# A change to a kernel

A Trainium2 kernel in Tile. Each change is traced through the code before it is run; then its result is given, and at the end why.

## The inputs

From the reference program:

~~~python
D_MODEL = 1024
BATCH = 1
SEQ = 1024
DEPTH = 1
CTX_LEN = 256
GRID_W = 64
RET_HEADS = 4
RET_DK = 128
RET_DV = 128
RET_QK = RET_HEADS * RET_DK
RET_V = RET_HEADS * RET_DV
DIFF_HEADS = 4
DIFF_HD = 64
DIFF_DV = 2 * DIFF_HD
DIFF_QK = DIFF_HEADS * 2 * DIFF_HD
DIFF_V = DIFF_HEADS * DIFF_DV
MIX_WIDTH = RET_V + DIFF_V
IN_COLS = 2 * RET_QK + 2 * RET_V + 2 * DIFF_QK + DIFF_V
D_FF = 2816
CONV_WIDTH = 3
CHUNK = 128
Q_BLOCK = 128
ROPE_BASE = 10000.0
EPS = 1e-6
GN_EPS = 1e-5
N_MOD = 6
kernel_name = "hybrid_retention_diffattn_dit_layer"
_drawn_inputs = setup_inputs
def setup_inputs(seed: int = 0) -> dict:
    key = jax.random.key(seed)
    ks = jax.random.split(key, 20)
    f32 = jnp.float32
    D = D_MODEL
    a = 5.0 + jnp.arange(RET_HEADS, dtype=f32)
    base_logit = jnp.log(2.0 ** a - 1.0)
    return {
        "x": jax.random.normal(ks[0], (BATCH, SEQ, D), f32),
        "c": jax.random.normal(ks[1], (BATCH, D), f32),
        "ctx": jax.random.normal(ks[2], (BATCH, CTX_LEN, D), f32),
        "c_ctx": jax.random.normal(ks[3], (D,), f32),
        "w_mod": jax.random.normal(ks[4], (DEPTH, D, N_MOD * D), f32) * (0.5 * D ** -0.5),
        "b_mod": jax.random.normal(ks[5], (DEPTH, N_MOD * D), f32) * 0.02,
        "norm1_g": 1.0 + 0.02 * jax.random.normal(ks[6], (DEPTH, D), f32),
        "w_in": jax.random.normal(ks[7], (DEPTH, D, IN_COLS), f32) * D ** -0.5,
        "ret_decay_logit": base_logit[None, None, :] + 0.1 * jax.random.normal(ks[8], (DEPTH, 2, RET_HEADS), f32),
        "ret_gn_g": 1.0 + 0.02 * jax.random.normal(ks[9], (DEPTH, 2, RET_V), f32),
        "diff_lambda": 0.1 * jax.random.normal(ks[10], (DEPTH, 4, DIFF_HD), f32),
        "diff_subln_g": 1.0 + 0.02 * jax.random.normal(ks[11], (DEPTH, DIFF_V), f32),
        "w_out": jax.random.normal(ks[12], (DEPTH, MIX_WIDTH, D), f32) * MIX_WIDTH ** -0.5,
        "norm2_g": 1.0 + 0.02 * jax.random.normal(ks[13], (DEPTH, D), f32),
        "w_up": jax.random.normal(ks[14], (DEPTH, D, 2 * D_FF), f32) * D ** -0.5,
        "conv_w": jax.random.normal(ks[15], (DEPTH, CONV_WIDTH, 2 * D_FF), f32) * CONV_WIDTH ** -0.5,
        "conv_b": 0.02 * jax.random.normal(ks[16], (DEPTH, 2 * D_FF), f32),
        "w_down": jax.random.normal(ks[17], (DEPTH, D_FF, D), f32) * D_FF ** -0.5,
        "final_g": 1.0 + 0.02 * jax.random.normal(ks[18], (D,), f32),
    }
def setup_inputs(seed=0):
    import zlib
    import numpy as np
    out = dict(_drawn_inputs(seed))
    spreads = {}
    factors = {'norm1_g': 6.214,
     'ret_gn_g': 8.0,
     'diff_lambda': 5.072,
     'diff_subln_g': 8.0,
     'norm2_g': 8.0,
     'conv_b': 8.0,
     'final_g': 2.903}
    for name, (base, spread) in spreads.items():
        noise = np.random.default_rng([zlib.crc32(name.encode()), seed]).standard_normal(out[name].shape)
        drawn = base * np.exp(spread * noise) if base else spread * noise
        out[name] = __import__('jax').numpy.asarray(drawn.astype(out[name].dtype))
    for name, factor in factors.items():
        out[name] = (out[name] * factor).astype(out[name].dtype)
    return out
~~~

## The kernel

This version passes the check below. Parts that the changes do not touch are left out, as marked.

~~~python
import itertools
from contextlib import ExitStack, nullcontext
import concourse.bass as bass
import concourse.tile as tile
from concourse import mybir
from concourse._compat import with_exitstack
F32 = mybir.dt.float32
F32R = mybir.dt.float32r
BF16 = mybir.dt.bfloat16
AF = mybir.ActivationFunctionType
ALU = mybir.AluOpType
AX = mybir.AxisListType
PSUM = bass.MemoryType.PSUM
DRAM = bass.MemoryType.DRAM
P = 128
D = 1024
KD = D // P
L = 1024
NT = L // P
# ... lines 20 to 23 left out
H = 4
DFF = 2816
NF = DFF // P
EPS = 1e-6
# ... lines 28 to 56 left out
OPS = dict(S="scores", M="least", E="exp", R="ratio", C="combine", T="turn", K="turned", V="values", O="out", Q="square", f="rstd", n="norm", Y="final", h="high", l="low")
TAU = dict(S0=0.6383, M0=1.1607, E0=1.3358, S1=0.0000, M1=0.2496, E1=0.5394, R=1.5264, C=1.9075, T0=2.7282, K0=2.9894, T1=2.0034, K1=2.3845, T2=2.5020, K2=2.8031, V0=3.2166, V1=3.3979, V2=3.4379, O=3.5960, Q=3.7453, f=4.1465, n=4.3243, Y=4.9985, h=5.1177, l=5.1770)
FORCE = (mybir.EngineType.PE, mybir.EngineType.DVE, mybir.EngineType.Activation, mybir.EngineType.SP)
def r32(ap):
    return ap.bitcast(F32)
@with_exitstack
def kernel_body(
# ... lines 64 to 74 left out
    w_out: bass.AP,
# ... lines 76 to 78 left out
):
    nc = tc.nc
    mm = nc.tensor.matmul
    kp = ctx.enter_context(tc.tile_pool(name="kp", bufs=1))
    edge = ctx.enter_context(tc.tile_pool(name="edge", bufs=1, side="right"))
    dr = ctx.enter_context(tc.tile_pool(name="dr", bufs=1, space=DRAM))
# ... lines 85 to 87 left out
        nc.vector.memset(pool.tile([P, n // 4], F32, name="pad", bufs=1), 0.0)
    pad(kp, 96)
    pad(edge, 224)
    ident = kp.tile([P, P], F32, name="ident")
    nc.sync.dma_start(out=ident, in_=consts[:, K_ID : K_ID + P])
    mhalf = kp.tile([P, 32], F32, name="mhalf")
    nc.vector.memset(mhalf, -0.5)
    ones = kp.tile([P, P], F32, name="ones")
# ... lines 96 to 102 stand in the diff
            if ins.engine not in engines:
                continue
            if ins.engine in last:
                tc.add_manual_dep(ins, last[ins.engine].name, mybir.DependencyInfo(mybir.DependencyClass.NoSync, mybir.DependencyReason.DATA), reason="order")
            last[ins.engine] = ins
    def passes(ps, lt, rt, first, last, more=False):
        lh, ll = lt
        rh, rl = rt
# ... lines 111 to 113 left out
    rqk_d = [dr.tile([P, NT, 4, P], F32, name=f"rqk{h}") for h in range(H)]
    kvg_d = [dr.tile([P, H, 4, 2, P], F32, name=f"kvg{g}") for g in range(NKT // 2)]
    ROW_KB, ROW_V, ROW_G, ROW_KF = 0, 1, 2, (3, 2)
    g1_d = dr.tile([P, D], F32, name="g1d")
    g2_d = dr.tile([P, D], F32, name="g2d")
    dq_d = [dr.tile([2, 64, 2, L], F32, name=f"dq{h}") for h in range(H)]
    dk_d = [dr.tile([2, 64, 2, LK], F32, name=f"dk{h}") for h in range(H)]
    dv_d = dr.tile([LK, 512], F32, name="dvd")
    x1_d = [dr.tile([P, D], F32, name=f"x1d{t}") for t in range(NT)]
    M = NF // 2
# ... lines 124 to 131 stand in the diff
    aload = ctx.enter_context(ExitStack())
    with ExitStack() as p1:
        pctx = p1.enter_context(ExitStack())
        late = p1.enter_context(ExitStack())
        wr = late.enter_context(tc.tile_pool(name="wr", bufs=2, side="right"))
        raws = ExitStack()
        xr = raws.enter_context(tc.tile_pool(name="xr", bufs=1, side="right"))
        hp = p1.enter_context(tc.tile_pool(name="hp", bufs=1))
        psl = p1.enter_context(ExitStack())
        psx = p1.enter_context(ExitStack())
        ps_a = psl.enter_context(tc.tile_pool(name="psa1", bufs=2, space=PSUM))
        pst = psx.enter_context(tc.tile_pool(name="pst1", bufs=3, space=PSUM))
        ps_b = psx.enter_context(tc.tile_pool(name="psb1", bufs=3, space=PSUM, side="right"))
        mm_tiles = [itertools.cycle([ps_a] * 2 + [ps_b] * 3)]
        def mm_tile(name):
            return next(mm_tiles[0]).tile([P, 512], F32, name=name, tag="mm")
# ... lines 148 to 158 left out
        n_slices = itertools.count()
        def slice_load(src):
            n = next(n_slices)
            raw = raw_pools[n % len(raw_pools)]().tile([P, 2, 512], F32, name="raw")
            nc.sync.dma_start(out=raw, in_=src)
            pool = slice_pools[n % len(slice_pools)]()
            whi = pool.tile([P, 2, 512], F32R, name="whi")
            wlo = pool.tile([P, 2, 512], F32R, name="wlo")
            return raw, whi, wlo
        def split_slice(raw, whi, wlo):
            nc.scalar.copy(whi, raw)
            nc.vector.tensor_tensor(out=wlo, in0=raw, in1=r32(whi), op=ALU.subtract)
        def stream_parts(b):
            sl = []
            def load():
                kk = len(sl)
                sl.append(slice_load(w_in[b][:, 2 * kk : 2 * kk + 2, :]))
                return sl[-1]
            def get(k, c0, c1):
                return tuple(t[:, k % 2, c0:c1] for t in sl[k // 2][1:])
            return get, load
        def stream_block(b):
            get, load = stream_parts(b)
            for _ in range(KD // 2):
                split_slice(*load())
# ... lines 184 to 192 left out
        def load_kvg(h, g, nm, r0, n, bufs=3):
# ... lines 194 to 200 left out
        def state_step(dst, prev, pu, h, d):
            if prev is None:
                nc.vector.tensor_copy(dst, pu)
            else:
                nc.vector.scalar_tensor_tensor(out=dst, in0=prev, scalar=cd[:, d * H + h : d * H + h + 1], in1=pu, op0=ALU.mult, op1=ALU.add)
# ... lines 206 to 212 left out
        class Step:
            def __init__(self, n):
# ... lines 215 to 217 left out
                qk = qks.pop(n)
# ... lines 219 to 222 left out
            def first_state(self):
# ... lines 224 to 228 left out
                for c in range(NTC):
                    dst = rt.tile([P, P], F32, name="Sf")
                    state_step(dst, prev, pu[:, c, :], self.h, 0)
                    prev = dst
# ... lines 233 to 238 left out
            def output(self):
# ... lines 240 to 249 left out
                rsqrt(self.ss, self.ss, 1.0, GN_EPS * P, 2)
# ... lines 251 to 255 left out
            def gate(self):
# ... lines 257 to 260 left out
                self.pool_ins = nc.gpsimd.tensor_tensor(out=self.y, in0=self.y, in1=self.sg, op=ALU.mult).ins
            def turn(self):
# ... lines 263 to 266 left out
                if self.t >= 4:
# ... lines 268 to 270 left out
                    if c == P:
                        nc.sync.dma_start(out=yr_d[1][:, self.h, o : o + 2 * P], in_=steps["out"][:, 0, :])
# ... lines 273 to 277 left out
                nc.vector.tensor_tensor(out=lo, in0=pt, in1=r32(hi), op=ALU.subtract)
                if c == P:
                    nc.sync.dma_start(out=yr_d[0][:, self.h, :, o : o + 2 * P], in_=r32(steps["out"]))
        steps, qks, kvgs = {}, {}, {}
        Sbs = []
        def states_before():
# ... lines 284 to 286 left out
            def ask():
                if pairs:
                    waiting.append(load_kvg(*pairs.pop(0), "b", ROW_KB, 2, bufs=5))
# ... lines 290 to 292 left out
        def states_after(seq, waiting, ask):
            kv = ahead = prev = Sb = None
            for h, c in seq + [(None, None)]:
                cur = ahead
                if c is not None:
                    if c % 2:
                        kv = waiting.pop(0)
                        ask()
                    ahead = h, c, kv[:, 0, c % 2, :], kv[:, 1, c % 2, :]
                if cur is not None:
# ... lines 303 to 305 left out
                    if cc == 1:
                        prev = None
                        Sb = sb.tile([P, NT, P], F32, name="Sb") if hc < H - 1 else rt.tile([P, NT, P], F32, name="Sb", bufs=1)
                        Sbs.append(Sb)
                    dst = rt.tile([P, P], F32, name="S0", tag="Sf") if cc == 1 else Sb[:, NT - 1 if cc == 0 else cc - 3, :]
                    state_step(dst, prev, pu, hc, 1)
                    prev = dst
                if c is not None:
                    yield
        def context_keys(h):
            steps["ctx"] = load_kvg(h, 0, "c", ROW_V, 2, 1)
        def outputs():
            n_steps = H * NT
            for n in range(-2, n_steps + 4):
# ... lines 320 to 325 left out
                yield
                if 0 <= n < n_steps:
                    steps[n].output()
                yield
# ... lines 330 to 337 left out
                yield
        side = {"g": iter(()), "rate": 0.0, "due": 0.0}
        def tick():
            side["due"] += side["rate"]
            while side["due"] >= 1.0:
                side["due"] -= 1.0
                next(side["g"], None)
# ... lines 345 to 355 left out
        def store_to(dst, func=AF.Copy, scale=1.0, c0=0, center=False):
            def fin(t, pt):
                st = ev.tile([P, 4, P], F32, name="st", bufs=3)
                nc.scalar.activation(st.rearrange("p h e -> p (h e)"), pt, func, scale=scale)
                if center:
# ... lines 361 to 363 left out
                    nc.vector.tensor_tensor(out=st, in0=st, in1=mu.unsqueeze(2).to_broadcast([P, 4, P]), op=ALU.subtract)
                nc.sync.dma_start(out=dst(c0 + t), in_=st)
# ... lines 366 to 376 left out
        def split_store(src, dst):
            n = src.shape[-1]
            hl = er.tile([P, 2, 512], F32R, name="xhl")
            nc.scalar.copy(hl[:, 0, :n], src)
            nc.vector.tensor_tensor(out=hl[:, 1, :n], in0=src, in1=r32(hl[:, 0, :n]), op=ALU.subtract)
            newest["sp"] = nc.sync.dma_start(out=dst.rearrange("m p a l -> (m p) a l"), in_=r32(hl[:, :, :n])).ins
        def rotated(pt, dst, rtab, blk, scale, col0, h, hf):
# ... lines 384 to 392 left out
            newest["dve"] = nc.vector.tensor_tensor(out=xa, in0=xa, in1=xb, op=ALU.add).ins
            c0 = col0 + hf * 512
            if blk == 32:
                split_store(xa, dst[h][:, :, :, c0 : c0 + 512])
            else:
                newest["sp"] = nc.sync.dma_start(out=dst[h][:, 4 * hf : 4 * hf + 4, :], in_=xa.rearrange("p (t l) -> p t l", l=P)).ins
# ... lines 399 to 408 left out
        def transposed(wget, dst, rtab, blk, scale, col0, order, nat=False, also=None):
# ... lines 410 to 456 left out
        def modulated2(i):
            acc = maccs.pop(i)
            if i in (0, 3):
                dst = g1_d if i == 0 else g2_d
# ... lines 461 to 479 left out
        with ExitStack() as p0:
            xp = p0.enter_context(tc.tile_pool(name="xp", bufs=1))
# ... lines 482 to 537 left out
            wget, load = stream_parts(2)
# ... lines 539 to 558 left out
            def second_half():
                rows = [xs[t] for t in range(4, 8)]
                for d in range(KD):
                    modulate(rows, d, 0, hT[0][1][:, d, :], hT[1][1][:, d, :])
                    yield
            def spare(n):
# ... lines 565 to 567 left out
            def context_rows():
                raws.close()
                cp = pctx.enter_context(tc.tile_pool(name="cp", bufs=1, side="right", reuse_waits="tile"))
                cT.extend(cp.tile([P, KD, LC], F32R, name=f"cT{a}") for a in range(2))
                for t, xt in enumerate(xc):
                    normalize(xt, t)
                    yield
                for d in range(KD):
                    modulate(xc, d, 1, cT[0][:, d, :], cT[1][:, d, :])
                    yield
# ... lines 578 to 582 left out
            raw, whi, wlo = load()
            for d in range(1, 4):
                weights(d)
            spare(SPARE[0])
# ... lines 587 to 609 left out
            nc.scalar.copy(whi[:, 0, :], raw[:, 0, :])
# ... lines 611 to 613 left out
            nc.scalar.copy(whi[:, 1, :], raw[:, 1, :])
            feature_high(0)
            nc.vector.tensor_tensor(out=wlo[:, 0, :], in0=raw[:, 0, :], in1=r32(whi[:, 0, :]), op=ALU.subtract)
# ... lines 617 to 619 left out
            spare(SPARE[1])
            for t in (2, 3):
                turned_to(t, 1, dve)
            nc.vector.tensor_tensor(out=wlo[:, 1, :], in0=raw[:, 1, :], in1=r32(whi[:, 1, :]), op=ALU.subtract)
            in_order(start)
            slices = {1: load()}
            for t in range(4, 8):
                row(t)
            part = [pool.tile([P, 512], F32, name="pn", tag="mm") for pool in (ps_a, ps_a, ps_b, ps_b)]
            xc, halves2, n_pinned = [], second_half(), None
            squared = {1: (None, 4, 5), 2: (6, None, None), 3: (7, None, None)}
            for d in range(KD):
                sq = squared.get(d, (None,) * 3)
                if d < KD - 1:
# ... lines 634 to 636 left out
                    if d in (0, 2):
                        slices[2 + d // 2] = load()
                    rw = row_out(d + 1)
                if d == 4:
                    n_pinned = len(nc.cur_bb.bb.instructions)
                    for t in range(NTC):
                        xc.append(xp.tile([P, D], F32, name=f"xc{t}"))
# ... lines 644 to 647 left out
                if d < KD - 1:
# ... lines 649 to 660 left out
                    if d in (0, 2, 4):
                        split_slice(*slices.pop(1 + d // 2))
                    for t in {2: (4, 5), 3: (6, 7)}.get(d, ()):
                        scaled1(xs[t], 2 + t)
                for t in range(1, 4):
                    value(d, t)
                    if d > 3 and t < 3:
                        next(halves2, None)
# ... lines 669 to 676 left out
        er = p1.enter_context(tc.tile_pool(name="er", bufs=2, reuse_waits="tile"))
        rp = p1.enter_context(tc.tile_pool(name="rp", bufs=1, reuse_waits="tile"))
        rc = late.enter_context(tc.tile_pool(name="rc", bufs=1, reuse_waits="tile"))
# ... lines 680 to 685 left out
        m2p = m2c.enter_context(tc.tile_pool(name="m2p", bufs=1, reuse_waits="tile"))
        raw_pools.append(lambda: m2p)
        slice_pools.append(lambda: m2p)
# ... lines 689 to 702 left out
        with tc.tile_pool(name="rc0", bufs=1) as r0:
# ... lines 704 to 707 left out
            for dst, c0, n in ((dec, K_REL, H * 2 * P), (qd, K_Q, H * 2 * P), (mk, K_M, 2 * P)):
                nc.sync.dma_start(out=dst, in_=consts[:, c0 : c0 + n].rearrange("p (h d l) -> p h d l", d=2, l=P) if dst is not mk else consts[:, c0 : c0 + n].rearrange("p (d l) -> p d l", d=2))
# ... lines 710 to 716 left out
            nc.vector.tensor_scalar(out=nlam, in0=ls[:, 1:2], scalar1=ls[:, 0:1], scalar2=LAMBDA_INIT, op0=ALU.subtract, op1=ALU.subtract)
# ... lines 718 to 752 left out
        raw_pools.pop()
        slice_pools.pop()
# ... lines 755 to 757 left out
        sb = rtx.enter_context(tc.tile_pool(name="sb", bufs=H - 1, side="right", reuse_waits="tile"))
        rt = rtx.enter_context(tc.tile_pool(name="rt", bufs=2, side="right", reuse_waits="tile"))
# ... lines 760 to 769 left out
        mm_tiles[0] = itertools.cycle([ps_a])
# ... lines 771 to 775 left out
        def loads(name, bufs=1, **kw):
            return aload.enter_context(tc.tile_pool(name=name, bufs=bufs, side="right", reuse_waits="tile", **kw))
        aq0, ak0, av, aq1, al = (loads(*args) for args in (("aq0",), ("ak0",), ("av", 2), ("aq1",), ("al", 2)))
        ak = [ak0]
        first_aT = ExitStack()
        at0 = first_aT.enter_context(tc.tile_pool(name="at0", bufs=2, side="right", reuse_waits="tile"))
        pss = {m: loads(f"pss{m}", space=PSUM) for m in (1, 0)}
        n_units = NT * H
        units = {}
        class Unit:
# ... lines 786 to 832 left out
            def rstd(self):
                nc.vector.scalar_tensor_tensor(out=self.ss, in0=self.e, scalar=EPS * P, in1=self.ss, op0=ALU.mult, op1=ALU.add)
                self.pool_ins = nc.gpsimd.tensor_tensor(out=self.ss, in0=self.ss, in1=mhalf[:, :1], op=ALU.pow)
            def norm(self):
                nc.scalar.activation(self.o, self.o, AF.Copy, scale=self.ss)
            def final(self):
                self.y = yraw("y12" if self.qt < 4 else "y22", self.h)[:, self.qt % 4 * P : (self.qt % 4 + 1) * P]
                self.py = psa.tile([P, P], F32, name="pty", tag="s", bufs=2)
                nc.tensor.transpose(self.py, self.o, ident)
            def high(self):
                nc.scalar.activation(self.y, self.py, AF.Copy, scale=self.gain)
            def low(self):
# ... lines 845 to 855 stand in the diff
        cur = {}
        def load(i):
            h, qt = divmod(i, NT)
            ms = ((1, 2), (0, 1)) if i == 0 else ((0, 2),)
            behind = iter(FIRST_LOADS if i == 0 else ())
            def spaced():
                n = next(behind, None)
                return nullcontext() if n is None else tc.issue_after(steps[n].pool_ins)
            if qt == 0:
                cur["k"] = ak[h % 2].tile([P, 2, LK], F32R, name="ks")
            if qt % 4 == 0:
                cur["q"] = (aq0, aq1)[qt // 4].tile([P, 2, 2, 4 * P], F32R, name="qhl")
            if qt % 4 == 0:
                for a in range(2):
                    with spaced():
                        nc.gpsimd.dma_start(out=cur["q"][a * 64 : (a + 1) * 64], in_=dq_d[h].rearrange("m p a l -> p a m l")[:, :, :, qt * P : (qt + 4) * P])
            if qt == 0:
                for m0, m1 in ms:
                    for a in range(2):
                        with spaced():
                            nc.gpsimd.dma_start(out=cur["k"][a * 64 : (a + 1) * 64, m0:m1], in_=dk_d[h].rearrange("m p a l -> p a m l")[:, a, m0:m1])
            if qt == 0:
                cur["v"] = av.tile([P, NKT, P], F32, name="va")
                nc.gpsimd.dma_start(out=cur["v"], in_=dv_d[:, h * P : (h + 1) * P].rearrange("(c p) e -> p c e", p=P))
            return dict(cur)
        warm = al.tile([P, 64], F32, name="warm", bufs=1)
        nc.scalar.activation(warm[:, 0:1], nlam, AF.Exp)
        fore = [load(i) for i in range(3)]
        for i in range(3):
            units[i] = Unit(i)
            vars(units[i]).update(fore[i])
        def begin(i, *todo):
            for op in todo:
                units[i].run(op)
                begun.add((i, op))
        class LastQueries:
# ... lines 892 to 912 left out
            def low(self):
                nc.vector.tensor_tensor(out=self.hl[:, 1, :], in0=self.xa, in1=r32(self.hl[:, 0, :]), op=ALU.subtract)
            def store(self):
                c0 = self.hf * 512
                nc.sync.dma_start(out=dq_d[self.h][:, :, :, c0 : c0 + 512].rearrange("m p a l -> (m p) a l"), in_=r32(self.hl))
            def copied(self):
                nc.scalar.activation(self.xa, self.pt, AF.Copy, scale=-DIFF_SCALE)
            def rotated_on_gpsimd(self):
# ... lines 921 to 924 left out
                for o, a, b, op in (
# ... lines 926 to 929 left out
                    (self.hl[:, 1, :], self.xa, r32(self.hl[:, 0, :]), ALU.subtract),
                ):
                    done.append(nc.gpsimd.tensor_tensor(out=o, in0=a, in1=b, op=op).ins)
# ... lines 933 to 943 left out
        begin(0, "R", "C")
# ... lines 945 to 956 left out
        qb.products(6, KD)
        qb.copied()
        begin(2, "E1", "S0")
        in_order(start, FORCE[:3])
        last_sum = qb.rotated_on_gpsimd()
        qb.store()
        psl.close()
# ... lines 964 to 970 stand in the diff
        return [op_tile(tag, k, f"{name}{k}") for k in range(4)]
    PLACES = dict(s2=0, s3=2, y12=4, y22=6)
    raw_tiles = {}
    def yraw(n, k):
        key = n, k // 2
        if key not in raw_tiles:
            raw_tiles[key] = opp.tile([P, 2, 512], F32, name=f"{n}{k // 2}", tag=f"r{PLACES[n] + k // 2}")
        return raw_tiles[key][:, k % 2, :]
# ... lines 979 to 992 stand in the diff
            op(o[:, 0, :], a, b, f)
            yield
            op(raw, a, b, f)
# ... lines 996 to 1041 stand in the diff
        at = p2.enter_context(tc.tile_pool(name="at", bufs=2, reuse_waits="tile"))
        psa = p2.enter_context(tc.tile_pool(name="psa", bufs=1, space=PSUM, reuse_waits="tile"))
        start = len(nc.cur_bb.bb.instructions)
        order = sorted(TAU.items(), key=lambda it: it[1] % 1.0)
        for n in range(n_units + 8):
            if 2 < n < n_units:
                units[n] = Unit(n)
                vars(units[n]).update(fore[n])
            for op, t in order:
# ... lines 1051 to 1060 stand in the diff
            if n + 3 < n_units:
                with tc.issue_after(units[n - 5].pool_ins.ins) if n >= 5 else nullcontext():
                    fore.append(load(n + 3))
# ... lines 1064 to 1070 stand in the diff
    wst = ctx_r.enter_context(tc.tile_pool(name="wst", bufs=2, side="right"))
    wop = ctx_r.enter_context(tc.tile_pool(name="wop", bufs=6, side="right"))
    def split_op(src):
        hi = wop.tile([P, 4, P], F32R, name="whi")
        lo = wop.tile([P, 4, P], F32R, name="wlo")
        nc.scalar.copy(hi, src)
        nc.vector.tensor_tensor(out=lo, in0=src, in1=r32(hi), op=ALU.subtract)
        return hi, lo
    def raw_load(name, src, pool=None):
        o = (pool or wst).tile([P, KD, P], F32, name=name)
        nc.sync.dma_start(out=o, in_=src)
# ... lines 1082 to 1089 left out
    rwp = rawp.enter_context(tc.tile_pool(name="rwp", bufs=1, side="right"))
    x1lS = ExitStack()
    x1lp = x1lS.enter_context(tc.tile_pool(name="x1l", bufs=1, side="right"))
    xo = x1lS.enter_context(tc.tile_pool(name="xo", bufs=1, side="right"))
    x1 = [(x1lp if t < 4 else x1hp).tile([P, D], F32, name=f"x1_{t}") for t in range(NT)]
    raw0 = rwp.tile([P, KD, 512], F32, name="raw0")
    sm2 = rwp.tile([P, 64], F32, name="sm2")
    for t in range(NT):
        nc.sync.dma_start(out=x1[t], in_=x[t * P : (t + 1) * P, :])
    def norm2(t):
# ... lines 1100 to 1107 stand in the diff
            nc.tensor.transpose(pt[:, i * P : (i + 1) * P], x1[4 * hf + i][:, d * P : (d + 1) * P], ident)
        if on_act:
            nc.scalar.activation(raw, pt, AF.Identity, scale=m2[:, 1, d : d + 1], bias=m2[:, 0, d : d + 1])
        else:
            nc.vector.tensor_scalar(out=raw, in0=pt, scalar1=m2[:, 1, d : d + 1], scalar2=m2[:, 0, d : d + 1], op0=ALU.mult, op1=ALU.add)
    def split_to(src, tt, c):
        nc.scalar.copy(tt[c][:, 0, :], src)
        nc.vector.tensor_tensor(out=tt[c][:, 1, :], in0=src, in1=r32(tt[c][:, 0, :]), op=ALU.subtract)
    def turned0():
        for d in range(KD):
            turned(0, d, raw0[:, d, :], d % 2 == 0)
            split_to(raw0[:, d, :], (B11, B21)[d // 4], d % 4)
            yield
# ... lines 1121 to 1124 left out
    def sums_in_place(a, b):
        a1, a2, b1, b2 = a[:, 0:4, :], a[:, 4:8, :], b[:, 0:4, :], b[:, 4:8, :]
        nc.gpsimd.tensor_tensor(out=b1, in0=b1, in1=b2, op=ALU.add)
        nc.gpsimd.tensor_tensor(out=a1, in0=b1, in1=a1, op=ALU.subtract)
        nc.gpsimd.tensor_tensor(out=a2, in0=a2, in1=a1, op=ALU.subtract)
    C = 512
    left, right = slice(0, C), slice(C, D)
    with ExitStack() as p3:
        psr = p3.enter_context(tc.tile_pool(name="psr", bufs=1, space=PSUM, side="right", reuse_waits="tile"))
        pso = p3.enter_context(tc.tile_pool(name="pso", bufs=1, space=PSUM, reuse_waits="tile"))
        def others(name):
            return [(psr if r < 2 else pso).tile([P, C], F32, name=f"{name}{r}", tag=f"o{r}") for r in range(4)]
        def out_product(ps, r, y, w, first):
            rs = slice(r * P, (r + 1) * P)
            for k in range(4):
                passes(ps, (y[k][:, 0, rs], y[k][:, 1, rs]), (w[k][:, 0, :], w[k][:, 1, :]), first and k == 0, k == 3, not first)
                tick()
        def to_x1(t, cols, ps):
            nc.vector.tensor_tensor(out=x1[t][:, cols], in0=ps, in1=x1[t][:, cols], op=ALU.add)
        def split_into(o, src):
            nc.scalar.copy(o[:, 0, :], src)
            nc.vector.tensor_tensor(out=o[:, 1, :], in0=src, in1=r32(o[:, 0, :]), op=ALU.subtract)
        def c_ops(n):
            o = [wst.tile([P, 2, C], F32R, name=n, tag=("wra", "wrb")[k % 2]) for k in range(4)]
# ... lines 1149 to 1159 stand in the diff
                nc.sync.dma_start(out=o[k], in_=wt_d[n][k])
            return o
        def split_all(tag, name, srcs):
            o = op_tiles(tag, name)
# ... lines 1164 to 1176 stand in the diff
        other = others("os")
# ... lines 1178 to 1187 stand in the diff
        other = others("of")
        for r in range(4):
            out_product(other[r], r, s1o, t1o, True)
# ... lines 1191 to 1203 stand in the diff
        beside(turned0(), 0.5, -3.0)
        for r in range(4):
            out_product(chain[r], r, s3o, t3o, False)
            to_x1(4 + r, right, chain[r])
# ... lines 1208 to 1219 stand in the diff
    cmb = ctx_t.enter_context(tc.tile_pool(name="cmb", bufs=1, reuse_waits="tile"))
    psA = ctx_r.enter_context(tc.tile_pool(name="psA", bufs=4, space=PSUM, reuse_waits="tile"))
    psB = ctx_r.enter_context(tc.tile_pool(name="psB", bufs=2, space=PSUM, reuse_waits="tile"))
# ... lines 1223 to 1229 stand in the diff
        def less(o, a, b):
            nc.vector.tensor_tensor(out=o, in0=a, in1=b, op=ALU.subtract)
        for c in range(4):
            r12 = tmpT.tile([P, 512], F32, name="r12", bufs=2)
            turned(1, c, r12, True)
            b11 = raw0[:, c, :]
            less(b11, r12, b11)
            yield
            r22 = tmpT.tile([P, 512], F32, name="r22")
            turned(1, c + 4, r22, True)
            split_to(b11, T1, c)
            split_to(r22, B22, c)
            less(r12, r22, r12)
            less(b11, r22, b11)
            split_to(r12, T3, c)
            yield
        for c in range(4):
            b11, b21 = raw0[:, c, :], raw0[:, c + 4, :]
            split_to(b11, T2, c)
            less(b21, b21, b11)
            split_to(b21, T4, c)
            yield
    def bank(name, pool=None):
        return (next(bank_cycle) if pool is None else pool).tile([P, 512], F32, name=name, tag="bank")
    def first_sum(chain, second):
        ua = cmb.tile([P, L], F32, name="ua", bufs=2)
        nc.scalar.copy(ua[:, :512], chain)
        nc.vector.tensor_tensor(out=ua[:, :512], in0=second, in1=ua[:, :512], op=ALU.add)
        return ua
    def combined(j):
        a, b = raws.pop(0)
        a1, a2, b1, b2 = a[:, 0:4, :], a[:, 4:8, :], b[:, 0:4, :], b[:, 4:8, :]
        if j < NSUM:
            s3 = cmb.tile([P, 4, P], F32, name="cmb", bufs=3)
            nc.gpsimd.tensor_tensor(out=s3, in0=b2, in1=a1, op=ALU.subtract)
            return dict(p3=a2, p4=b2, p5=b1, p6=a1, p7=s3)
        s1, s2, s3 = [cmb.tile([P, 4, P], F32, name="cmb", bufs=3) for _ in range(3)]
        nc.gpsimd.tensor_tensor(out=s1, in0=b1, in1=b2, op=ALU.add)
        nc.gpsimd.tensor_tensor(out=s2, in0=s1, in1=a1, op=ALU.subtract)
        nc.gpsimd.tensor_tensor(out=s3, in0=a1, in1=b1, op=ALU.subtract)
        nc.gpsimd.tensor_tensor(out=b1, in0=a2, in1=s2, op=ALU.subtract)
        return dict(p1=a1, p2=a2, p3=b1, p4=b2, p5=s1, p6=s2, p7=s3)
    chain, second, first, fifth, third = {}, {}, {}, {}, {}
# ... lines 1273 to 1277 left out
    for j in range(NPRE):
        chain[j] = bank("chain", psA)
        product(chain[j], early[j][0], B11, True)
        second[j] = bank("second", psB)
        product(second[j], early[j][1], B21, True)
        if j < 2:
            split_ahead += [split_op(ops[i][("p5", "p3")[j]]) for i in range(NSUM)]
            first[j] = first_sum(chain[j], second[j])
    pstS.close()
    psC = ctx_r.enter_context(tc.tile_pool(name="psC", bufs=2, space=PSUM, side="right"))
    for j, pool in enumerate((psA, psC)):
        fifth[j] = bank("fifth", pool)
        product(fifth[j], split_ahead[j], T1, True)
    for j, pool in enumerate((psB, psC)):
        third[j] = bank("third", pool)
        product(third[j], split_ahead[NSUM + j], B22, True)
# ... lines 1294 to 1296 left out
    bank_cycle = itertools.cycle([psC] * 2 + [psB] * 2 + [psA] * 4)
    with ExitStack() as p4:
        up = p4.enter_context(tc.tile_pool(name="up", bufs=2, side="right", reuse_waits="tile"))
# ... lines 1300 to 1309 left out
        third_b = p4.enter_context(tc.tile_pool(name="third_b", bufs=1, side="right", reuse_waits="tile"))
        raws.append(up_load(NSUM))
        held = {}
        def down_operands(j, g):
# ... lines 1314 to 1317 left out
            if not odd:
                s34 = up.tile([P, 2, 512], F32, name="s34", bufs=1)
                nc.vector.tensor_tensor(out=s34[:, 0, :], in0=lo, in1=hi, op=ALU.subtract)
# ... lines 1321 to 1325 left out
            nc.vector.tensor_tensor(out=s21[:, 0, :], in0=s21[:, 1, :], in1=held["lo"], op=ALU.subtract)
            eng.dma_start(out=a_d[1][m], in_=s21)
            nc.vector.tensor_tensor(out=held["s34"][:, 1, :], in0=lo, in1=s21[:, 0, :], op=ALU.subtract)
            eng.dma_start(out=a_d[2][m], in_=held["s34"])
        class Block:
            def __init__(self, j):
# ... lines 1332 to 1334 left out
                if j < NPRE:
                    self.chain = chain[j]
                if j in first:
                    self.ua, self.third, self.fifth = first[j], third[j], fifth[j]
            def split(self, *ps):
                for p in ps:
                    self.halves[p] = split_op(self.ops[p])
            def op(self, p):
                if p not in self.halves:
                    self.split(p)
                return self.halves.pop(p)
            def begin(self):
                j = self.j
                if j >= NPRE:
                    self.chain, second[j] = bank("chain"), bank("second")
                    product(self.chain, self.op("p1"), B11, True)
                    product(second[j], self.op("p2"), B21, True)
                if j not in first:
                    self.ua = first_sum(self.chain, second[j])
                self.ub = up.tile([P, L], F32, name="ub")
            def sixth(self):
                product(self.chain, self.op("p6"), T2, False)
            def sixth_out(self):
                return nc.scalar.copy(self.ua[:, 512:], self.chain).ins
# ... lines 1359 to 1363 left out
            def fifth_new(self):
                self.third = self.fifth = bank("third")
                product(self.third, self.op("p5"), T1, True)
            def seventh(self):
                product(self.chain, self.op("p7"), T3, False)
            def seventh_out(self):
                nc.scalar.copy(self.ub[:, 512:], self.chain)
                nc.vector.tensor_tensor(out=self.ub[:, 512:], in0=self.fifth, in1=self.ub[:, 512:], op=ALU.add)
            def fourth(self):
                product(self.chain, self.op("p4"), T4, False)
            def fourth_out(self):
                nc.scalar.copy(self.ub[:, :512], self.chain)
            def middle(self, other):
                self.sixth()
                copied = self.sixth_out()
                if self.j == 3:
                    with tc.issue_after(copied):
                        other.left_middle()
                    other.left_sides()
                with tc.issue_after(copied) if self.j < 6 else nullcontext():
                    other.right_middle()
                    other.silu()
                other.right_sides()
                other.multiplied()
# ... lines 1388 to 1390 left out
            def end(self):
                product(self.third, self.op("p3"), B22, False)
# ... lines 1393 to 1411 left out
        raws.append(up_load(NSUM + 1))
# ... lines 1413 to 1416 left out
        b0.split("p6")
        b1.split("p6")
        b0.sixth()
        b0.split("p7", "p4")
# ... lines 1421 to 1423 left out
        b1.split("p7", "p4")
# ... lines 1425 to 1433 left out
        b2.ua = first_sum(b2.chain, second[2])
        b2.split("p6")
# ... lines 1436 to 1439 left out
        b2.split("p5", "p7")
        b3 = Block(3)
        b3.split("p1")
# ... lines 1443 to 1446 left out
        b3.split("p2")
# ... lines 1448 to 1461 left out
        for j in range(3, NF):
            if j + 1 < NF:
                raws.append(up_load(j + 1))
# ... lines 1465 to 1475 left out
        def split1(src):
            hi, lo = split_op(src.rearrange("p (a b) -> p a b", b=P))
# ... lines 1478 to 1483 left out
        for m in range(2):
            pa = flat(raw_load("wra", a_d[0][m].rearrange("p c (a b) -> p (c a) b", b=P)))
            pb = wst.tile([P, KD, P], F32, name="wrb")
            for r in range(2):
                nc.sync.dma_start(out=pb[:, 4 * r : 4 * r + 4, :], in_=w_down[2 * m + r][:, :C].rearrange("p (a b) -> p a b", b=P))
            pb = flat(pb)
            for i, cc in enumerate((c1, c2)):
                step(cc, split1(pa[:, i * C : (i + 1) * C]), split1(pb[:, i * C : (i + 1) * C]), m == 0, False)
# ... lines 1492 to 1498 left out
    with ExitStack() as p5:
        dop = p5.enter_context(tc.tile_pool(name="dop", bufs=2, side="right", reuse_waits="tile"))
        fin = p5.enter_context(tc.tile_pool(name="fin", bufs=1, side="right", reuse_waits="tile"))
        wres = p5.enter_context(tc.tile_pool(name="wres", bufs=1, reuse_waits="tile"))
        slots = itertools.cycle(("wra", "wrb"))
        def a_pair(i, m, n=2, alone=False):
            raw = raw_load(next(slots), a_d[i][m].rearrange("p c (a b) -> p (c a) b", b=P)) if n == 2 else wst.tile([P, KD, P], F32, name=next(slots))
            if n == 1:
                nc.sync.dma_start(out=raw[:, 0:4, :], in_=a_d[i][m][:, 0, :].rearrange("p (a b) -> p a b", b=P))
            raw = flat(raw)[:, : n * C]
            if alone:
                return [split1(raw[:, c * C : (c + 1) * C]) for c in range(n)]
# ... lines 1511 to 1520 left out
        W = {}
# ... lines 1522 to 1545 left out
        def add_to(pd, r, c):
            for t in range(4):
                dst = acc[4 * r + t][:, halves[c]]
# ... lines 1549 to 1553 left out
        def gated(t, c, src=None, xt=None):
            if xt is None:
                xt = x1_half(t, c)
            dst = acc[t][:, halves[c]]
# ... lines 1558 to 1568 left out
        def scaled(t, c0, c1_):
# ... lines 1570 to 1575 left out
        for m in range(M):
            s2, s1 = a_pair(1, m)
            t1 = split1(W[m, 0, 0])
# ... lines 1579 to 1590 left out
        for m in range(M):
            s3, s4 = a_pair(2, m)
# ... lines 1593 to 1609 left out
        def right_half(t, o):
            dst = acc[t][:, C:]
            nc.vector.tensor_tensor(out=dst, in0=o, in1=dst, op=ALU.add)
            squared(t, 1)
        def gained(r):
            dst = acc[r][:, C:]
# ... lines 1616 to 1703 left out
def kernel(**inputs):
# ... lines 1705 to 1708 left out
    args = [nc.dram_tensor(n, v.shape, mybir.dt.from_np(v.dtype), kind="ExternalInput").ap() for n, v in arrays.items()]
# ... lines 1710 to 1714 left out
~~~

## The check

Each version is built for the chip and then run in the instruction-level simulator with its race detector on. The run must end, and the outputs must be finite and agree with the reference within bounds. A version can fail by a data race, a semaphore race, a deadlock, NaN or inf, wrong values, a read of memory that it has not written, or a refusal by the build. The simulator fills memory that was never written with NaN and refuses most reads of bytes that still belong to an earlier tile. Tile gives a tile its slot at its first write; tiles of one tag take their slots in the order in which the code first writes them, while other ready work may be reordered; a deadlock over slots is found when the kernel is built.

## Change 1, to the kernel above

~~~diff
--- before.py
+++ after.py
@@ -96,7 +96,7 @@
     nc.vector.memset(ones, 1.0)
     def rsqrt(out_ap, in_ap, mul, eps, n):
         nc.vector.tensor_scalar(out=out_ap, in0=in_ap, scalar1=mul, scalar2=eps, op0=ALU.mult, op1=ALU.add)
-        nc.gpsimd.tensor_tensor(out=out_ap, in0=out_ap, in1=mhalf[:, :n], op=ALU.pow)
+        return nc.gpsimd.tensor_tensor(out=out_ap, in0=out_ap, in1=mhalf[:, :n], op=ALU.pow).ins
     def in_order(start, engines=FORCE, end=None):
         last = {}
         for ins in nc.cur_bb.bb.instructions[start:end]:
@@ -124,8 +124,7 @@
     a_d = [[dr.tile([P, 2, 512], F32, name=f"ad{i}_{m}") for m in range(M)] for i in range(3)]
     a_d.append([dr.tile([P, 2, 512], F32, name=f"ad3_{m}") for m in range((M + 1) // 2)])
     yr_d = [dr.tile([P, H, 2, 512], F32, name="yrd0"), dr.tile([P, H, 512], F32, name="yrd1")]
-    wb_d = {b: [dr.tile([P, 2, 512], F32, name=f"wbd{b}{c}") for c in range(4)] for b in ("t1", "w22")}
-    wt_d = {b: [dr.tile([P, 512], F32, name=f"wtd{b}{c}") for c in range(4)] for b in ("t3", "t4")}
+    wt_d = {b: [dr.tile([P, 512], F32, name=f"wtd{b}{c}") for c in range(4)] for b in ("t1", "t2", "t3", "t4")}
     m2 = kp.tile([P, 2, KD], F32, name="m2")
     nlam = kp.tile([P, 1], F32, name="nlam")
     subg = kp.tile([P, H], F32, name="subg")
@@ -845,11 +844,11 @@
                 if self.qt == 3:
                     opb[self.h] = op_tile("b", self.h)
                     nc.scalar.copy(opb[self.h][:, 0, :], yraw("y12", self.h))
-                    later.append((opb[self.h][:, 1, :], yraw("y12", self.h), r32(opb[self.h][:, 0, :]), ALU.subtract))
+                    later.append(dict(out=opb[self.h][:, 1, :], in0=yraw("y12", self.h), in1=r32(opb[self.h][:, 0, :]), op=ALU.subtract))
                 if self.qt == 7:
                     s2, y22, y12 = (yraw(n, self.h) for n in ("s2", "y22", "y12"))
-                    later.append((s2, y22, yraw("s3", self.h), ALU.subtract))
-                    later.append((y12, y12, s2, ALU.subtract))
+                    later.append(dict(out=s2, in0=y22, in1=yraw("s3", self.h), op=ALU.subtract))
+                    later.append(dict(out=y12, in0=y12, in1=s2, op=ALU.subtract))
             def run(self, op):
                 f, *g = op
                 getattr(self, OPS[f])(*(int(x) for x in g))
@@ -964,7 +963,7 @@
     ctx_y = ctx.enter_context(ExitStack())
     opp = ctx_y.enter_context(tc.tile_pool(name="opp", bufs=1, reuse_waits="tile"))
     wrS = ExitStack()
-    wrp = wrS.enter_context(tc.tile_pool(name="wrp", bufs=7, reuse_waits="tile"))
+    wrp = wrS.enter_context(tc.tile_pool(name="wrp", bufs=2, reuse_waits="tile"))
     def op_tile(tag, k, name=None):
         return opp.tile([P, 2, 512], F32R, name=name or f"op{tag}{k}", tag=f"{tag}{k}")
     def op_tiles(tag, name):
@@ -979,14 +978,21 @@
     opb, later = {}, []
     u_ops, v_ops, w_ops, a_ops = {}, {}, {}, {}
     def weight_blocks():
+        for k in range(4):
+            a_ops[k] = op_tile("a", k, "y11o")
+            nc.gpsimd.dma_start(out=a_ops[k], in_=yr_d[0][:, k])
+        for k in range(0, 4, 2):
+            yraw("s3", k)
+            nc.sync.dma_start(out=raw_tiles["s3", k // 2], in_=yr_d[1][:, k : k + 2])
         g1 = opp.tile([P, D], F32, name="g1", tag="r1")
         nc.sync.dma_start(out=g1, in_=g1_d)
         raws = {}
-        def load(c):
-            raws[c] = {}
-            for n, half, k in (("w11", 0, c), ("w21", 0, 4 + c), ("w12", 1, c), ("w22", 1, 4 + c)):
-                raws[c][n] = wrp.tile([P, 512], F32, name="woraw")
-                nc.sync.dma_start(out=raws[c][n], in_=w_out[half][:, k, :])
+        blocks = {"w11": (0, 0), "w21": (0, 4), "w12": (1, 0), "w22": (1, 4)}
+        def load(c, *names):
+            for n in names:
+                half, k = blocks[n]
+                raws[c, n] = wrp.tile([P, 512], F32, name=n, bufs=1 if n == "w22" else 2)
+                nc.sync.dma_start(out=raws[c, n], in_=w_out[half][:, k + c, :])
         def op(o, a, b, f):
             nc.gpsimd.tensor_tensor(out=o, in0=a, in1=b, op=f)
         def split(o, raw, a, b, f):
@@ -996,46 +1002,41 @@
             yield
             op(o[:, 1, :], raw, r32(o[:, 0, :]), ALU.subtract)
             yield
-        stages = itertools.cycle(range(4))
-        def staged(dst, *args):
-            o = op_tile("a", next(stages), "stage")
-            yield from split(o, *args)
-            nc.sync.dma_start(out=dst, in_=r32(o))
-        load(0)
-        for c in range(4):
-            if c < 3:
-                load(c + 1)
-            w11, w21, w12, w22 = (raws[c][n] for n in ("w11", "w21", "w12", "w22"))
-            ga, gb = g1[:, :512], g1[:, 512:]
-            u_ops[c], v_ops[c], w_ops[c] = (op_tile(t, c, n) for t, n in (("u", "w11o"), ("v", "w21o"), ("w", "t2o")))
-            yield from split(u_ops[c], w11, w11, ga, ALU.mult)
-            yield from split(v_ops[c], w21, w21, ga, ALU.mult)
-            op(w12, w12, gb, ALU.mult)
-            yield
-            yield from staged(wb_d["w22"][c], w22, w22, gb, ALU.mult)
-            yield from staged(wb_d["t1"][c], w11, w12, w11, ALU.subtract)
-            op(w12, w22, w12, ALU.subtract)
-            nc.sync.dma_start(out=wt_d["t3"][c], in_=w12)
-            yield
-            yield from split(w_ops[c], w22, w22, w11, ALU.subtract)
-            op(w21, w21, w22, ALU.subtract)
-            nc.sync.dma_start(out=wt_d["t4"][c], in_=w21)
-            yield
-        for k in range(4):
-            a_ops[k] = op_tile("a", k, "y11o")
-            nc.gpsimd.dma_start(out=a_ops[k], in_=yr_d[0][:, k])
-        for k in range(0, 4, 2):
-            yraw("s3", k)
-            nc.sync.dma_start(out=raw_tiles["s3", k // 2], in_=yr_d[1][:, k : k + 2])
+        def kept(n, c, o, a, b):
+            op(o, a, b, ALU.subtract)
+            nc.sync.dma_start(out=wt_d[n][c], in_=o)
+        load(0, "w11", "w21", "w12", "w22")
         for k in range(4):
             for a in range(2):
                 s3, part = yraw("s3", k), r32(a_ops[k][:, a, :])
                 op(s3, *((part, s3, ALU.subtract) if a == 0 else (s3, part, ALU.add)))
                 yield
-        while True:
-            if later:
-                op(*later.pop(0))
+        for c in range(4):
+            if c < 3:
+                load(c + 1, "w11", "w21", "w12")
+            w11, w21, w12, w22 = (raws[c, n] for n in ("w11", "w21", "w12", "w22"))
+            ga, gb = g1[:, :512], g1[:, 512:]
+            u_ops[c], v_ops[c], w_ops[c] = (op_tile(t, c, n) for t, n in (("u", "w11o"), ("v", "w21o"), ("w", "w22o")))
+            yield from split(u_ops[c], w11, w11, ga, ALU.mult)
+            yield from split(v_ops[c], w21, w21, ga, ALU.mult)
+            op(w12, w12, gb, ALU.mult)
             yield
+            yield from split(w_ops[c], w22, w22, gb, ALU.mult)
+            kept("t1", c, w11, w12, w11)
+            yield
+            kept("t3", c, w12, w22, w12)
+            yield
+            kept("t2", c, w22, w22, w11)
+            yield
+            kept("t4", c, w21, w21, w22)
+            if c < 3:
+                load(c + 1, "w22")
+            yield
+    def next_op():
+        if later:
+            nc.gpsimd.tensor_tensor(**later.pop(0))
+        else:
+            next(prep, None)
     prep = weight_blocks()
     with ExitStack() as p2:
         gap = p2.enter_context(tc.tile_pool(name="gap", bufs=1, reuse_waits="tile")).tile([P, GAP], F32, name="gap")
@@ -1051,10 +1052,10 @@
                 u = n - int(t)
                 if 0 <= u < n_units and (u, op) not in begun:
                     units[u].run(op)
-                if op == "f" and n >= 3:
-                    with tc.issue_after(units[u].pool_ins.ins) if 0 <= u < n_units else nullcontext():
+                if op == "f" and 5 <= n < n_units + 4:
+                    with tc.issue_after(units[u].pool_ins.ins):
                         for _ in range(3):
-                            next(prep)
+                            next_op()
             if n == 5:
                 first_aT.close()
                 ak.append(loads("ak1"))
@@ -1064,7 +1065,7 @@
         in_order(start)
         tc.add_manual_dep(last_sum, units[0].pool_ins.ins.name, mybir.DependencyInfo(mybir.DependencyClass.NoSync, mybir.DependencyReason.DATA), reason="order")
     while later:
-        next(prep)
+        next_op()
     aload.close()
     wrS.close()
     ctx_r = ctx.enter_context(ExitStack())
@@ -1100,8 +1101,9 @@
         nc.sync.dma_start(out=x1_d[t], in_=x1[t])
         sq = xo.tile([P, D], BF16, name="sq2")
         nc.scalar.activation(sq, x1[t], AF.Square, accum_out=sm2[:, t : t + 1])
-        rsqrt(sm2[:, t : t + 1], sm2[:, t : t + 1], 1.0 / D, EPS, 1)
+        power = rsqrt(sm2[:, t : t + 1], sm2[:, t : t + 1], 1.0 / D, EPS, 1)
         nc.vector.tensor_scalar(out=x1[t], in0=x1[t], scalar1=sm2[:, t : t + 1], scalar2=None, op0=ALU.mult)
+        return power
     def turned(hf, d, raw, on_act):
         pt = turn_tile[0]()
         for i in range(4):
@@ -1149,11 +1151,6 @@
             for k in range(4):
                 split_into(o[k], yraw(n, k))
             return o
-        def loaded(tag, src, name):
-            o = op_tiles(tag, name)
-            for k in range(4):
-                nc.gpsimd.dma_start(out=o[k], in_=src[k])
-            return o
         def raw_sums(n, tag):
             o = [wop.tile([P, C], F32, name=n, tag=tag) for _ in range(4)]
             for k in range(4):
@@ -1164,13 +1161,17 @@
             for k in range(4):
                 split_into(o[k], srcs[k])
             return o
-        spare = [psr.tile([P, C], F32, name="spare", tag=f"o{r}") for r in range(2)]
-        chain = [psr.tile([P, C], F32, name=f"oc{r}", tag=f"c{r}") for r in range(4)]
+        for r in range(2):
+            psr.tile([P, C], F32, name="spare", tag=f"o{r}")
+        chain = [psr.tile([P, C], F32, name=f"oc{r}", tag=f"c{r}") for r in (3, 0, 1, 2)]
+        chain = chain[1:] + chain[:1]
         for r in range(4):
             out_product(chain[r], r, a_ops, u_ops, True)
             to_x1(r, left, chain[r])
-        t1o = loaded("u", wb_d["t1"], "t1o")
+        t2raw = raw_sums("t2", "whi")
+        t1raw = raw_sums("t1", "wlo")
         s2o = c_ops("s2")
+        t2o = split_all("u", "t2o", t2raw)
         for k in range(4):
             for a in range(2):
                 nc.gpsimd.tensor_tensor(out=yraw("s2", k), in0=yraw("s2", k), in1=r32(a_ops[k][:, a, :]), op=ALU.add)
@@ -1178,10 +1179,10 @@
         for r in range(4):
             out_product(other[r], r, opb, v_ops, True)
             to_x1(r, left, other[r])
-        w22o = loaded("v", wb_d["w22"], "w22o")
+        t1o = split_all("v", "t1o", t1raw)
         s1o = split_all("a", "s1o", [yraw("s2", k) for k in range(4)])
         for r in range(4):
-            out_product(chain[r], r, s2o, w_ops, False)
+            out_product(chain[r], r, s2o, t2o, False)
             to_x1(r, right, chain[r])
         t3raw = raw_sums("t3", "whi")
         s4o = split_all("b", "s4o", [yraw("y12", k) for k in range(4)])
@@ -1191,13 +1192,13 @@
             to_x1(4 + r, right, other[r])
         t4raw = raw_sums("t4", "wlo")
         s3o = c_ops("s3")
-        t3o = split_all("w", "t3o", t3raw)
+        t3o = split_all("u", "t3o", t3raw)
         for r in range(4):
-            out_product(other[r], r, s4o, w22o, False)
+            out_product(other[r], r, s4o, w_ops, False)
             to_x1(r, right, other[r])
             norm2(r)
         y22o = split_all("a", "y22o", [yraw("y22", k) for k in range(4)])
-        t4o = split_all("u", "t4o", t4raw)
+        t4o = split_all("v", "t4o", t4raw)
         B11 = [op_tile("r", k, f"B11{k}") for k in range(4)]
         B21 = [op_tile("r", 4 + k, f"B21{k}") for k in range(4)]
         turn_tile = [lambda c=itertools.cycle(range(2)): psr.tile([P, 512], F32, name="pt3", tag=f"o{next(c)}")]
@@ -1208,12 +1209,13 @@
         pre = [raw_load("wra" if j < 2 else "wrb", w_up[j]) for j in range(NPRE)]
         early = [[split_op(a[:, c : c + 4, :]) for c in (0, 4)] for a in pre]
         raws = [up_load(j) for j in range(NSUM)]
-        for a, b in raws:
-            sums_in_place(a, b)
-        for r in range(4):
+        sums_in_place(*raws[0])
+        for r in (3, 0, 1, 2):
             out_product(chain[r], r, y22o, t4o, False)
             to_x1(4 + r, left, chain[r])
-            norm2(4 + r)
+            scaled = norm2(4 + r)
+        with tc.issue_after(scaled):
+            sums_in_place(*raws[1])
         beside(iter(()), 0.0)
     x1lS.close()
     ctx_t = ctx.enter_context(ExitStack())
@@ -1223,7 +1225,7 @@
     pstS = ExitStack()
     pst = pstS.enter_context(tc.tile_pool(name="pst3", bufs=2, space=PSUM, side="right", reuse_waits="tile"))
     turn_tile[0] = lambda: pst.tile([P, 512], F32, name="pt3", tag="tr")
-    T1, B22, T2, T3, T4 = (op_tiles(tag, n) for tag, n in (("b", "T1"), ("a", "B22"), ("v", "T2"), ("w", "T3"), ("u", "T4")))
+    T1, B22, T2, T3, T4 = (op_tiles(tag, n) for tag, n in (("b", "T1"), ("a", "B22"), ("u", "T2"), ("w", "T3"), ("v", "T4")))
     tmpS = ExitStack()
     tmpT = tmpS.enter_context(tc.tile_pool(name="tmpT", bufs=1, side="right"))
     def turned1():
~~~

### Trace

1. Hunks in order.
 - `rsqrt` returns the Pool `pow` instruction.
 - `wb_d` is dropped; `wt_d` gains "t1" and "t2".
 - `later` holds keyword dicts.
 - `wrp` goes from 7 shared slots to tags w11/w21/w12 (2 slots each) and w22 (1 slot).
 - `weight_blocks`: the y11o and s3 loads come first, the s3 sums come next, w22 is kept in tag `w`, and t1..t4 are stored raw. The endless tail becomes `next_op`.
 - The prep pump runs for `5 <= n < n_units + 4`; the drain uses `next_op`.
 - `norm2` returns the power instruction.
 - Out-projection: `loaded` is gone, `spare` is unnamed, chain tags are asked for as c3,c0,c1,c2, t2/t1 come through `raw_sums`, and operand tags move among u/v/w. The last chain loop runs 3,0,1,2 and the second `sums_in_place` goes behind it.
 - T2/T3/T4 take tags u/w/v.

2. `wrp` space. Each tile is 512*4 = 2048 bytes. Before: 7*2048 = 14336. After: (2+2+2+1)*2048 = 14336. No growth. `dr` tiles made in comprehensions under `bufs=1` already need a tag per `name`, so the sixteen names make sixteen tags.

3. Does the pump make enough trips? n_units = 32, so n = 5..35, which is 31 trips and 93 calls. Prep yields: 8 for the s3 sums; per c, 3 (w11) + 3 (w21) + 1 (w12) + 3 (w22) + 4 (t1,t3,t2,t4) = 14, times 4 = 56. Total 64. `later` receives 4 entries from qt 3 and 8 from qt 7, so 12. Even if all 12 fell inside, 81 calls remain for 64 yields. The stores and operand dicts are therefore all emitted inside the loop.

4. Last trips. Unit 31's `low` (TAU 5.1770) runs at n = 36, after the pump's last n = 35. Its two entries remain, and `while later: next_op()` emits both. `next_op` cannot spin, because with `later` nonempty it always pops. `next(prep, None)` tolerates the exhausted generator.

5. Is `units[u].pool_ins` there? For "f", u = n - 4, so 1..31. `units[u].run(op)` stands just above in the same trip, and `rstd` sets `pool_ins`. A begun "f" would have set it earlier. `.ins` is taken from the returned object, as the untouched loads do.

6. s3 before its readers. The first call at n = 5 issues the y11o and s3 loads, g1, the w loads, and the first sum. Calls at n = 5..7 number 9, covering all 8 sums. The first reader of s3 is unit 7's `later` entry, appended at n = 12 (fraction .1770 falls after .1465) and emitted at n = 13. `yr_d` was stored by `turn` in the first phase, earlier in the code, so the moved loads still follow their writers. The sums use `part - s3`, then `s3 + part`, as before.

7. Tag r1 is shared by g1 and s2 for heads 2 and 3. Could an s2 write come ahead of a g1 read and hang Pool on its own slot? Unit 23's `low` is at n = 28, after that trip's pump. Calls through n = 28: 24*3 = 72. `later` took 1+2+1+2+1 = 7, leaving 65 for prep. g1's last read is the second w22 product of c = 3: 8 + 42 + 3 + 3 + 1 = 57 yields before that split, so its two products are calls 58 and 59. 65 > 59, and prep is finished by then. The s2 write comes after every g1 access, so no cycle.

8. Values inside one c. After the splits, w11, w21, w22 hold scaled blocks (`op(raw, a, b, f)` writes them back) and w12 is scaled by `gb`. t1: w11 = w12 - w11. t3: w12 = w22 - w12, with w22 still plain. t2: w22 = w22 - w11 (t1). t4: w21 = w21 - w22 (t2). These are the old formulas: old t2 was `w22 - w11` after t1, and old t4 used the raw half `split` had written. In-place elementwise out = in0 or in1 was already used for w12 and w21.

9. Slots of `wrp`. c = 0 starts with w22 loaded by `load(0, ...)`. At its end, `kept("t4")` reads w22, then `load(1, "w22")` reuses the single slot; its earlier readers (w22's split, t3, t2 and its store, t4) all stand before it. At c = 1, `load(2, w11, w21, w12)` takes c = 0's slots, whose stores and operations are behind it. At c = 3 nothing loads. Every wait points backwards in the code, so the forced SP order closes no loop. The t2 store may still read w22 when the load comes: Tile makes the load wait for release. The Trainium skill says queue order alone would not order two DMAs, so the semaphore is what counts, and Tile tracks that access.

10. The manual edge puts `last_sum` behind unit 0's power at n = 4. A write into memory still held by its tiles must come later than that. Prep now starts at n = 5 behind unit 1's power, and the first opp raw write by `high` is also at n = 5. The delay removes risk.

11. Out-projection operands:
 - u: u_ops, t2o, t3o, T2. v: v_ops, t1o, t4o, T4. w: w_ops (w22), T3.
 - `split_all("u","t2o")` follows the a_ops*u_ops products.
 - t1o follows opb*v_ops.
 - t3o follows s2o*t2o.
 - t4o follows s1o*t1o.
 - T2 follows s3o*t3o, T3 follows s4o*w_ops, and T4 follows y22o*t4o.
 Each predecessor's last read is emitted first. The pairings remain s2*t2, s1*t1, s4*w22, s3*t3, y22*t4.

12. `wop` slots, 6 per tag: whi takes t2raw (4), then t3raw (4). t3raw's third tile waits for t2raw's first, whose split is already emitted. wlo takes t1raw then t4raw, with t1o between. The early `split_op` tiles follow t3o and t4o. Sizes are [P,512] against [P,4,P], both 2 KiB. Does each `wt_d` row have a writer? t1..t4 for c 0..3 are stored in step 8, before these loads.

13. PSUM. The tiles c3,c0,c1,c2 rotated by `chain[1:] + chain[:1]` give indices 0,1,2,3. Tags differ with one slot each; psr has 6 banks and pso 2, 8 in all as before. The unwritten spares take no slot. Each chain keeps its accumulation sequence; reversing r in the last round changes only which finishes first. x1 rows 4+r are independent columns of `sm2`.

14. `issue_after(scaled)`: the power is a Pool instruction and the sums are Pool instructions. Does `raws[1]` exist? The later appends `up_load(NSUM)` and `up_load(NSUM + 1)`, then `up_load(j + 1)` from j = 3, make NSUM 2. Nothing in the power depends on raws[1]; `combined` reads it afterwards. No cycle.

15. Engine rules: Pool touches only SBUF tiles; t1 and t2 are split by ScalarE copy and a VectorE subtract into F32R, as t3 and t4 already are. `loaded` and `wb_d` have no remaining use in the printed lines.

16. Weighing: no fault found. The riskiest access is the s2 write into g1's slot r1, closed by 65 prep calls at n = 28 against the last g1 read at call 59. Next is the single w22 slot, closed by the `load(c + 1, "w22")` placed after `kept("t4", ...)`. The forecast is a pass, with remaining doubt in pool placement that the printed lines do not settle.

Verdict before the run: it passes the check (chance of passing: 88 in 100).

### Result

The version passed the check.

## Why change 1 passed

A near version deadlocked:

~~~text
DeadlockException: Deadlock detected!
Tile woraw_5119 (needed by I-5120, InstDMACopy from kernel.py::994) is waiting for a slot of tag 'woraw' (without tag= or offset=, a tile's tag is its name) of pool 'wrp' (bufs=7); all of that tag's slots are held by woraw_4951, woraw_4953, woraw_4955, woraw_4957, woraw_5113, woraw_5115, woraw_5117.
Tile s21_6671 (needed by I-6738, InstTensorTensor from kernel.py::1034) is waiting for a slot of tag 'r1' of pool 'opp' (bufs=1); all of that tag's slots are held by g1_4949.
Tile y22o0_7525 (needed by I-7529, InstTensorCopy from kernel.py::1144) is waiting for a slot of tag 'a0' of pool 'opp' (bufs=1); all of that tag's slots are held by s1o0_7277.
[cut]
~~~

From that version to this one:

~~~diff
--- before.py
+++ after.py
@@ -964,5 +964,5 @@
     opp = ctx_y.enter_context(tc.tile_pool(name="opp", bufs=1, reuse_waits="tile"))
     wrS = ExitStack()
-    wrp = wrS.enter_context(tc.tile_pool(name="wrp", bufs=7, reuse_waits="tile"))
+    wrp = wrS.enter_context(tc.tile_pool(name="wrp", bufs=2, reuse_waits="tile"))
     def op_tile(tag, k, name=None):
         return opp.tile([P, 2, 512], F32R, name=name or f"op{tag}{k}", tag=f"{tag}{k}")
@@ -988,9 +988,10 @@
         nc.sync.dma_start(out=g1, in_=g1_d)
         raws = {}
-        def load(c):
-            raws[c] = {}
-            for n, half, k in (("w11", 0, c), ("w21", 0, 4 + c), ("w12", 1, c), ("w22", 1, 4 + c)):
-                raws[c][n] = wrp.tile([P, 512], F32, name="woraw")
-                nc.sync.dma_start(out=raws[c][n], in_=w_out[half][:, k, :])
+        blocks = {"w11": (0, 0), "w21": (0, 4), "w12": (1, 0), "w22": (1, 4)}
+        def load(c, *names):
+            for n in names:
+                half, k = blocks[n]
+                raws[c, n] = wrp.tile([P, 512], F32, name=n, bufs=1 if n == "w22" else 2)
+                nc.sync.dma_start(out=raws[c, n], in_=w_out[half][:, k + c, :])
         def op(o, a, b, f):
             nc.gpsimd.tensor_tensor(out=o, in0=a, in1=b, op=f)
@@ -1005,5 +1006,5 @@
             op(o, a, b, ALU.subtract)
             nc.sync.dma_start(out=wt_d[n][c], in_=o)
-        load(0)
+        load(0, "w11", "w21", "w12", "w22")
         for k in range(4):
             for a in range(2):
@@ -1013,6 +1014,6 @@
         for c in range(4):
             if c < 3:
-                load(c + 1)
-            w11, w21, w12, w22 = (raws[c][n] for n in ("w11", "w21", "w12", "w22"))
+                load(c + 1, "w11", "w21", "w12")
+            w11, w21, w12, w22 = (raws[c, n] for n in ("w11", "w21", "w12", "w22"))
             ga, gb = g1[:, :512], g1[:, 512:]
             u_ops[c], v_ops[c], w_ops[c] = (op_tile(t, c, n) for t, n in (("u", "w11o"), ("v", "w21o"), ("w", "w22o")))
@@ -1029,4 +1030,6 @@
             yield
             kept("t4", c, w21, w21, w22)
+            if c < 3:
+                load(c + 1, "w22")
             yield
     def next_op():
~~~

The fragile place is the raw weight ring `wrp`. `in_order` forces SP to follow code order, and `kept` now stores `w11`, `w12`, `w22` and `w21` straight from their raw tiles on SP. A load that needs a slot must therefore stand after the SP store that frees it.

In the near version `load(0)` took four of seven `woraw` slots. `load(c + 1)` at the top of c = 0 took three more, and its fourth tile, `woraw_5119`, needed a slot still held by c = 0. Each of c = 0's four tiles is released only after an SP store emitted later: `w12` after the `t3` store, `w11` after the `t1` store and the `t2` subtraction. The load waits for the store while SP order puts the store behind the load. The message names tile, DMA and holders; the SP edge comes from the code. The waits on `g1_4949` and `s1o0_7277` are likely consequences.

Before the change, `w11` was touched by no SP store after its load: `t1` went out through a `stage` tile, so Pool alone freed the slot.

Now w11, w21 and w12 have two slots each, so `load(c + 1, "w11", "w21", "w12")` waits at most for tiles of c - 1, whose stores are already emitted. The single w22 slot is refilled by `load(c + 1, "w22")` after `kept("t4", c, w21, w21, w22)`.

The trace in hindsight. The forecast was right. Step 9 decided it: it walked the `wrp` slots per tag, placed each load after the stores that free its slot, and checked this against the forced SP order. The near deadlock is the case in which that check fails. Step 16 ranked the g1 slot r1 first and the w22 slot second; the near run shows the raw ring was what broke. The counts hold on recount: 93 calls, 64 yields, 12 entries, and 65 prep calls at n = 28 against g1's last read at call 59. Step 13 has one slip: the last round runs r as 3, 0, 1, 2, which is a rotation and not a reversal; its conclusion stands. Step 14 inferred NSUM = 2 from later loads, since its defining line is left out. The pass settles the doubt over pool placement for the build and the simulator; no chip run is shown.

To carry over. When a store is moved to read directly from a load buffer on an engine with forced order, check for each load that every store freeing its slot is emitted earlier in the code; one tile too few in a shared ring closes a cycle.
